# A change to a kernel

A Trainium2 kernel in Tile. Each change is traced through the code before it is run; then its result is given, and at the end why.

## The inputs

From the reference program:

~~~python
D_MODEL = 1024
BATCH = 1
SEQ = 1024
DEPTH = 2
DEC_BATCH = 1
DEC_SEQ = 512
PAST_LEN = 128
GRID_W = 64
BLOCK = 128
EPS = 1e-6
ROPE_THETA = 10000.0
A_HEADS = 8
A_KV_HEADS = 2
A_HEAD_DIM = 64
A_GROUP = A_HEADS // A_KV_HEADS
A_WIDTH = A_HEADS * A_HEAD_DIM
A_KV_WIDTH = A_KV_HEADS * A_HEAD_DIM
B_HEADS = 4
B_KEY_DIM = 64
B_VAL_DIM = 128
RET_CHUNK = 128
B_QK_WIDTH = B_HEADS * B_KEY_DIM
B_V_WIDTH = B_HEADS * B_VAL_DIM
C_HEADS = 16
C_KV_HEADS = 2
C_HEAD_DIM = 64
C_GROUP = C_HEADS // C_KV_HEADS
C_WIDTH = C_HEADS * C_HEAD_DIM
C_KV_WIDTH = C_KV_HEADS * C_HEAD_DIM
WINDOW = 128
REL_BUCKETS = 32
REL_MAX_DIST = 128
AB_SPLITS = [A_WIDTH, A_KV_WIDTH, A_KV_WIDTH, A_WIDTH, B_QK_WIDTH, B_QK_WIDTH, B_V_WIDTH, B_V_WIDTH]
AB_IN = sum(AB_SPLITS)
AB_OUT = A_WIDTH + B_V_WIDTH
C_IN = 2 * C_WIDTH + 2 * C_KV_WIDTH
C_OUT = C_WIDTH
N_EVEN = (DEPTH + 1) // 2
N_ODD = DEPTH // 2
kernel_name = 'hybrid_axial_retention_window_encoder'
F32 = jnp.float32
def setup_inputs(seed: int = 0) -> dict:
    key = jax.random.key(seed)
    ks = jax.random.split(key, 12)
    nrm = jax.random.normal
    base_decay = np.log(-np.log(1.0 - 2.0 ** (-5.0 - np.arange(B_HEADS)))).astype(np.float32)
    return {
        'x_prompt': nrm(ks[0], (BATCH, SEQ, D_MODEL), F32),
        'x_sample': nrm(ks[1], (DEC_BATCH, DEC_SEQ, D_MODEL), F32),
        'norm_g': 1.0 + 0.02 * nrm(ks[2], (DEPTH, D_MODEL), F32),
        'w_in_ab': nrm(ks[3], (N_EVEN, D_MODEL, AB_IN), F32) * (D_MODEL ** -0.5),
        'qk_norm_a': 1.0 + 0.02 * nrm(ks[4], (N_EVEN, 2, A_HEAD_DIM), F32),
        'ret_decay': jnp.asarray(base_decay) + 0.05 * nrm(ks[5], (N_EVEN, 2, B_HEADS), F32),
        'w_out_ab': nrm(ks[6], (N_EVEN, AB_OUT, D_MODEL), F32) * (AB_OUT ** -0.5),
        'w_in_c': nrm(ks[7], (N_ODD, D_MODEL, C_IN), F32) * (D_MODEL ** -0.5),
        'sink_c': 0.5 * nrm(ks[8], (N_ODD, C_HEADS), F32),
        'w_out_c': nrm(ks[9], (N_ODD, C_OUT, D_MODEL), F32) * (C_OUT ** -0.5),
        'rel_bias': 0.5 * nrm(ks[10], (REL_BUCKETS, C_HEADS), F32),
        'final_norm': 1.0 + 0.02 * nrm(ks[11], (D_MODEL,), F32),
    }
def setup_inputs(seed=0):
    import zlib
    import numpy as np
    out = dict(_drawn_inputs(seed))
    spreads = {}
    factors = {'norm_g': 3.317, 'qk_norm_a': 8.0, 'sink_c': 64.0, 'final_norm': 8.002}
    for name, (base, spread) in spreads.items():
        noise = np.random.default_rng([zlib.crc32(name.encode()), seed]).standard_normal(out[name].shape)
        drawn = base * np.exp(spread * noise) if base else spread * noise
        out[name] = __import__('jax').numpy.asarray(drawn.astype(out[name].dtype))
    for name, factor in factors.items():
        out[name] = (out[name] * factor).astype(out[name].dtype)
    return out
~~~

## The kernel

This version passes the check below. Parts that the changes do not touch are left out, as marked.

~~~python
import numpy as np
import concourse.bass as bass
import concourse.tile as tile
from concourse import mybir
from concourse.masks import make_identity
from concourse._compat import with_exitstack
F32 = mybir.dt.float32
F32R = mybir.dt.float32r
BF16 = mybir.dt.bfloat16
AF = mybir.ActivationFunctionType
ALU = mybir.AluOpType
AX = mybir.AxisListType
PSUM = bass.MemoryType.PSUM
DRAM = bass.MemoryType.DRAM
P = 128
D = 1024
KT = D // P
NB = 12
SEQS = ((0, 8), (8, 12))
NG = 3
GB = 4
CW = 256
EPS = 1e-6
NEG = -1e30
@with_exitstack
def trunk_kernel(ctx, tc, x, wab, woab, wc, woc, gT, qkg, ret, sink, relb, fng,
                 ropeA, ropeB, dist, kdist, qdist, onehot, wmask, out):
    nc = tc.nc
    dma = nc.sync.dma_start
    const = ctx.enter_context(tc.tile_pool(name="const", bufs=1))
    xp = ctx.enter_context(tc.tile_pool(name="xp", bufs=1))
    wp = ctx.enter_context(tc.tile_pool(name="wp", bufs=1))
    st = ctx.enter_context(tc.tile_pool(name="st", bufs=1))
    wk = ctx.enter_context(tc.tile_pool(name="wk", bufs=1))
    pp = ctx.enter_context(tc.tile_pool(name="pp", bufs=1, space=PSUM))
    dr = ctx.enter_context(tc.tile_pool(name="dr", bufs=1, space=DRAM))
    BUFS = dict(E=12, S4=3, S2=3, H=4, Q=6, T=3, O=2)
    SIZE = dict(E=512, S4=1024, S2=512, H=512, Q=512, T=512, O=512)
    def buf(tag, name, n=None, dt=F32):
        t = wk.tile([P, SIZE[tag]], dt, tag=tag, name=name, bufs=BUFS[tag])
        return t if n is None else t[:, :n]
    def ps_s(name):
        return pp.tile([P, 1024], F32, tag="s", name=name, bufs=2)
    def ps_t(name):
        return pp.tile([P, 512], F32, tag="tr", name=name, bufs=2)
    def ps_p(name):
        return pp.tile([P, 512], F32, tag="pj", name=name, bufs=2)
    def small(name, n, bufs=2):
        return st.tile([P, n], F32, tag=name, name=name, bufs=bufs)
    def mm(ps, lhsT, rhs, start, stop):
        nc.tensor.matmul(ps, lhsT=lhsT, rhs=rhs, start=start, stop=stop)
    def bcast(ap, n):
        return bass.AP(ap.tensor, ap.offset, [[0, P], [1, n]])
    def rstd_of(ss, n, width, tag, bufs=2):
        ms = small(tag + "m", width, bufs)
        nc.vector.tensor_scalar(ms, ss, 1.0 / n, EPS, ALU.mult, ALU.add)
        r = small(tag + "r", width, bufs)
        nc.gpsimd.tensor_tensor(r, ms, nhalf[:, :width], ALU.pow)
        return r
    def scale_pool(o, i, s):
        nc.gpsimd.tensor_scalar(o, i, s, 1.0, ALU.mult, ALU.mult)
    def split(hi, lo, src, scale):
        if scale is None:
            nc.scalar.activation(hi, src, AF.Copy)
            nc.vector.tensor_tensor(lo, src, hi.bitcast(F32), ALU.subtract)
        else:
            nc.scalar.activation(hi, src, AF.Copy, scale=scale)
            nc.vector.scalar_tensor_tensor(lo, src, scale, hi.bitcast(F32), ALU.mult, ALU.subtract)
    X = {}
    def split_x(src, k, t, scale):
        for s in "hl":
            X[s, k, t] = xp.tile([P, 512], F32R, tag=f"x{s}{k}{t}", name=f"x{s}{k}{t}")
        split(X["h", k, t], X["l", k, t], src, scale)
    def load_w(arr, c, tag):
        ts = []
        for i in range(KT // 2):
            raw = wp.tile([P, 2 * CW], F32, tag="wraw", name="wraw", bufs=2)
            dma(out=raw, in_=arr[c, :, 2 * i:2 * i + 2, :].rearrange("p k n -> p (k n)"))
            w = wp.tile([P, 2, 2 * CW], F32R, tag=tag, name=tag, bufs=4)
            nc.gpsimd.tensor_scalar(w[:, 0, :], raw, 1.0, 1.0, ALU.mult, ALU.mult)
            nc.gpsimd.tensor_tensor(w[:, 1, :], raw, w[:, 0, :].bitcast(F32), ALU.subtract)
            ts.append(w)
        def get(s, k, a=0, n=CW):
            o = (k % 2) * CW + a
            return ts[k // 2][:, s, o:o + n]
        return get
    def proj_tm(ps, w, b):
        t, o = b // GB, (b % GB) * P
        for k in range(KT):
            xh, xl = X["h", k, t][:, o:o + P], X["l", k, t][:, o:o + P]
            mm(ps, xh, w(0, k), k == 0, False)
            mm(ps, xh, w(1, k), False, False)
            mm(ps, xl, w(0, k), False, k == KT - 1)
    def proj_pair(w, b, name):
        ps = ps_p(name)
# ... lines 96 to 106 stand in the diff
        ss = small(tag, 1, bufs)
        junk = buf("O", "junk", src.shape[-1])
        nc.scalar.activation(junk, src, AF.Square, accum_out=ss)
        return ss
    def block_rstd(halves):
        s0, s1 = (sumsq(h, f"ss{i}") for i, h in enumerate(halves))
        ss = small("ssum", 1, 4)
        nc.vector.tensor_tensor(ss, s0, s1, ALU.add)
        return rstd_of(ss, D, 1, "nx", 4)
    def to_x(blocks, t, layer):
        for k in range(KT):
            ps = ps_t("trx")
            for j in range(GB):
                transpose(ps[:, j * P:(j + 1) * P], blocks[j][k // 4][:, (k % 4) * P:(k % 4 + 1) * P])
            split_x(ps, k, t, g_sb[:, layer * KT + k:layer * KT + k + 1])
    def load_block(src, name):
        hs = []
        for i in range(2):
            h = buf("E", f"{name}{i}")
# ... lines 126 to 152 stand in the diff
            dma(out=o, in_=od[k][t])
            g = buf("H", "mg")
            dma(out=g, in_=gd[k][t])
            m = buf("H", "mm")
            nc.gpsimd.tensor_tensor(m, o, g, ALU.mult)
            split_x(m, k, t, 0.5)
        x1 = [load_block(res(t * GB + j), "xr") for j in range(GB)]
        for c in range(4):
            w = load_w(warr, c, "wg" if c % 2 else "w")
            for j in range(0, GB, 2):
                ps = proj_pair(w, t * GB + j, "pso")
                for i in range(2):
                    sl = x1[j + i][c // 2][:, (c % 2) * CW:(c % 2 + 1) * CW]
                    nc.vector.tensor_tensor(sl, ps[:, i * CW:(i + 1) * CW], sl, ALU.add)
        finish(t, x1)
    def scratch(name):
        return [[dr.tile([P, 512], F32, name=f"{name}{k}{t}")[:] for t in range(NG)] for k in range(KT)]
    o_ab, g_ab, o_c, g_c = scratch("oab"), scratch("gab"), scratch("oc"), scratch("gc")
    x1_d = [dr.tile([P, D], F32, name=f"x1d{b}")[:] for b in range(NB)]
    q_d = [[dr.tile([P, 512], F32, name=f"qd{g}_{b}")[:] for b in range(NB)] for g in range(2)]
    brow_d = dr.tile([16, 512], F32, name="browd")[:]
    btab_d = dr.tile([16, P, 512], F32, name="btabd")[:]
    sp_d = {(n, i): dr.tile([P, 1024 if i == 0 else 512], F32, name=f"sp{n}{i}")[:]
            for n in ("ak", "av", "ch", "cl", "cv") for i in range(2)}
    ident = const.tile([P, P], F32, name="ident")
    make_identity(nc, ident)
    nhalf = const.tile([P, 16], F32, name="nhalf")
    nc.vector.memset(nhalf, -0.5)
    g_sb = const.tile([P, 2 * KT], F32, name="g_sb")
    lg = const.tile([P, 8], F32, name="lg")
    kdec = const.tile([P, 8], F32, name="kdec")
    cdec = const.tile([P, 8], F32, name="cdec")
    sink_s = const.tile([P, 16], F32, name="sink_s")
    def start_group(t):
        blocks = [load_block(x[t * GB + j], "xb") for j in range(GB)]
        if t == 0:
            dma(out=g_sb, in_=gT)
        for hs in blocks:
            r = block_rstd(hs)
            for h in hs:
                scale_pool(h, h, r)
        to_x(blocks, t, 0)
    w_next = load_w(wab, 0, "wg")
    start_group(0)
    dma(out=lg, in_=bcast(ret, 8))
    nc.scalar.activation(lg, lg, AF.Exp)
    nc.vector.tensor_scalar(lg, lg, -1.0, None, ALU.mult)
    kd_s = small("kd_s", 8, 1)
    dma(out=kd_s, in_=kdist)
    nc.vector.tensor_tensor(kdec, kd_s, lg, ALU.mult)
    nc.scalar.activation(kdec, kdec, AF.Exp)
    nc.scalar.activation(cdec, lg, AF.Exp, scale=float(P))
    dma(out=sink_s, in_=bcast(sink, 16))
    ropeb = buf("S4", "ropeb").rearrange("p (f b d) -> p f b d", f=2, b=8)
    dma(out=ropeb, in_=ropeB)
    dist_s = buf("T", "dist_s", 256).rearrange("p (a i) -> p a i", a=2)
    dma(out=dist_s, in_=dist)
    qd_s = buf("T", "qd_s", 256).rearrange("p (a i) -> p a i", a=2)
    dma(out=qd_s, in_=qdist)
    mrel = buf("S2", "mrel").rearrange("p (h i) -> p h i", h=4)
    qdec = buf("S4", "qdec").rearrange("p (h a i) -> p h a i", h=4, a=2)
    for h in range(4):
        nc.vector.tensor_scalar(mrel[:, h], dist_s[:, 0], lg[:, h:h + 1], None, ALU.mult)
        nc.vector.scalar_tensor_tensor(mrel[:, h], dist_s[:, 1], lg[:, 4 + h:5 + h], mrel[:, h], ALU.mult, ALU.add)
        nc.scalar.activation(mrel[:, h], mrel[:, h], AF.Exp)
        for i in range(2):
            nc.scalar.activation(qdec[:, h, i], qd_s[:, i], AF.Exp, scale=lg[:, 4 * i + h:4 * i + h + 1])
    start_group(1)
    start_group(2)
    oh = buf("H", "oh")
    dma(out=oh[:32], in_=onehot)
    rb = small("rb", 16, 1)
    dma(out=rb[:32], in_=relb)
    wm = buf("H", "wm")
    dma(out=wm[:16], in_=wmask)
    pb = ps_p("pb")
    mm(pb[:16], rb[:32], oh[:32], True, True)
    nc.vector.tensor_tensor(wm[:16], pb[:16], wm[:16], ALU.add)
    dma(out=brow_d, in_=wm[:16])
    dma(out=btab_d, in_=bass.AP(brow_d.tensor, brow_d.offset, [[512, 16], [0, P], [1, 512]]))
    def v4(t):
        return t.rearrange("p (b i) -> p b i", b=GB)
    def retention(h, w, b0, b1):
        n = b1 - b0
        stt = buf("S4" if n == 8 else "S2", "stt").rearrange("p (b e) -> p b e", e=P)
        nc.gpsimd.memset(stt[0:64, 0, :], 0.0)
        nc.gpsimd.memset(stt[64:128, n - 1, :], 0.0)
        kv = ps_s("kv").rearrange("p (b e) -> p b e", e=P)
        parts = list(range(0, n, GB))
        tiles = []
        for i0 in parts:
            zs = []
            ta, tb = v4(buf("T", "ta")), v4(buf("T", "tb"))
            for j in range(0, GB, 2):
                ps = proj_pair(w, b0 + i0 + j, "psb")
                z = buf("E", "z")
                nc.scalar.activation(z, ps, AF.Copy)
                z = z.rearrange("p (b d) -> p b d", b=2)
                zs.append(z)
                cosb, sinb = (ropeb[:, f, i0 + j:i0 + j + 2, :] for f in range(2))
                for i in range(2):
                    zi = z[:, :, i * 64:(i + 1) * 64]
                    nc.vector.tensor_tensor(ta[:, j:j + 2, i * 64:i * 64 + 64], zi, cosb, ALU.mult)
                    for f in range(2):
                        nc.gpsimd.tensor_tensor(
                            tb[:, j:j + 2, i * 64 + f * 32:i * 64 + f * 32 + 32], zi[:, :, (1 - f) * 32:(2 - f) * 32],
                            sinb[:, :, f * 32:f * 32 + 32], ALU.mult)
            vs = [zs[j // 2][:, j % 2, 128:256] for j in range(GB)]
            qk = v4(buf("Q", "qk"))
            nc.vector.tensor_tensor(qk, ta, tb, ALU.add)
            kfb = v4(buf("Q", "kfb"))
            for i in range(2):
                nc.vector.tensor_scalar(kfb[:, :, i * 64:i * 64 + 64], qk[:, :, 64:128],
                                        kdec[:, 4 * i + h:4 * i + h + 1], 0.125, ALU.mult, ALU.mult)
            pt = v4(ps_t("ptq"))
            for j in range(GB):
                transpose(pt[:, j, :], qk[:, j, :])
            qT, kT = v4(buf("H", "qT"))[:64], v4(buf("H", "kT"))[:64]
            nc.scalar.activation(qT, pt[0:64], AF.Copy)
            nc.scalar.activation(kT, pt[64:128], AF.Copy)
            qfb = v4(buf("Q", "qfb"))
            for i in range(2):
                nc.vector.tensor_tensor(qfb[64 * i:64 * i + 64], qT,
                                        qdec[:64, h, i, :].unsqueeze(1).to_broadcast([64, GB, P]), ALU.mult)
            pss = v4(ps_t("pss"))
            for j in range(GB):
                mm(kv[:, i0 + j, :], kfb[:, j, :], vs[j], True, True)
                mm(pss[:, j, :], kT[:, j, :], qT[:, j, :], True, True)
            sT = v4(buf("E", "sT"))
            nc.vector.scalar_tensor_tensor(sT, pss, 0.125, mrel[:, h].unsqueeze(1).to_broadcast([P, GB, P]),
                                           ALU.mult, ALU.mult)
            tiles.append((vs, qfb, sT))
        for i in range(n - 1):
            nc.vector.scalar_tensor_tensor(stt[0:64, i + 1, :], stt[0:64, i, :], cdec[0:64, h:h + 1],
                                           kv[0:64, i, :], ALU.mult, ALU.add)
            j = n - 1 - i
            nc.vector.scalar_tensor_tensor(stt[64:128, j - 1, :], stt[64:128, j, :], cdec[64:128, 4 + h:5 + h],
                                           kv[64:128, j, :], ALU.mult, ALU.add)
        for i0, (vs, qfb, sT) in zip(parts, tiles):
            po = ps_t("po")
            pov = v4(po)
            for j in range(GB):
                mm(pov[:, j, :], sT[:, j, :], vs[j], True, False)
                mm(pov[:, j, :], qfb[:, j, :], stt[:, i0 + j, :], False, True)
            sq = buf("O", "sq")
            nc.scalar.activation(sq, po, AF.Square)
            ss = small("ssb", GB)
            nc.vector.tensor_reduce(ss, v4(sq), AX.X, ALU.add)
            r = rstd_of(ss, P, GB, "rb")
            on = v4(buf("O", "on"))
            nc.vector.tensor_tensor(on, pov, r.unsqueeze(2).to_broadcast([P, GB, P]), ALU.mult)
            pt = ps_t("pto")
            for j in range(GB):
                transpose(v4(pt)[:, j, :], on[:, j, :])
            oT = buf("H", "oT")
            nc.scalar.activation(oT, pt, AF.Copy)
            dma(out=o_ab[4 + h][(b0 + i0) // GB], in_=oT)
    for h in range(4):
        w = w_next
        w_next = load_w(wab, h + 1, "wg" if h % 2 else "w")
        for (b0, b1) in SEQS:
            retention(h, w, b0, b1)
    ropes = buf("S4", "ropes").rearrange("p (f b d) -> p f b d", f=2, b=8)
    dma(out=ropes, in_=ropeA)
    qkg_s = buf("S2", "qkg_s", 256).rearrange("p (a f d) -> p a f d", a=2, f=2)
    dma(out=qkg_s.rearrange("p a f d -> p (a f d)"), in_=bcast(qkg, 256))
    nc.vector.tensor_scalar(qkg_s[:, 0], qkg_s[:, 0], 0.125, None, ALU.mult)
    rq, rk = (buf("S4", n).rearrange("p (f b d) -> p f b d", f=2, b=8) for n in ("rq", "rk"))
    for i, r_ in enumerate((rq, rk)):
        for f in range(2):
            nc.vector.tensor_tensor(r_[:, f], ropes[:, f],
                                    qkg_s[:, i, f, :].unsqueeze(1).to_broadcast([P, 8, 64]), ALU.mult)
    def rope_norm(z, tb, nh, pos, tab, outs):
        z, tb = (a.rearrange("p (b h d) -> p b h d", b=2, h=nh) for a in (z, tb))
        nc.scalar.activation(tb, z, AF.Square)
        ss = small(f"ssa{nh}", 2 * nh)
        nc.vector.tensor_reduce(ss.rearrange("p (b h) -> p b h", b=2), tb, AX.X, ALU.add)
        r = rstd_of(ss, 64, 2 * nh, f"ra{nh}").rearrange("p (b h) -> p b h", b=2)
        nc.vector.tensor_tensor(z, z, r.unsqueeze(3).to_broadcast([P, 2, nh, 64]), ALU.mult)
        cosb, sinb = tab[:, 0, pos:pos + 2, :], tab[:, 1, pos:pos + 2, :]
        for f in range(2):
            nc.gpsimd.tensor_tensor(
                tb[:, :, :, f * 32:f * 32 + 32], z[:, :, :, (1 - f) * 32:(2 - f) * 32],
                sinb[:, :, f * 32:f * 32 + 32].unsqueeze(2).to_broadcast([P, 2, nh, 32]), ALU.mult)
        nc.vector.tensor_tensor(z, z, cosb.unsqueeze(2).to_broadcast([P, 2, nh, 64]), ALU.mult)
        for j in range(2):
            for o in outs(j):
                nc.vector.tensor_tensor(o, z[:, j], tb[:, j], ALU.add)
    def seq_tiles(dt, *names):
        return [[buf("S4", n + "0", None, dt), buf("S2", n + "1", None, dt)] for n in names]
    def at(pair, b):
        return pair[0][:, b * P:(b + 1) * P] if b < 8 else pair[1][:, (b - 8) * P:(b - 7) * P]
    def group(pair, t):
        return pair[0][:, t * 512:(t + 1) * 512] if t < 2 else pair[1]
    def spill(pair, name):
        for i in range(2):
            dma(out=sp_d[name, i], in_=pair[i].bitcast(F32))
    def unspill(pair, name, i):
        nc.gpsimd.dma_start(out=pair[i], in_=sp_d[name, i])
    wkv = w_next
    kv_raw = []
    wq0 = load_w(wab, 5, "w")
    for p in range(NB // 2):
        b = 2 * p
        ps = proj_pair(wkv, b, "pskv").rearrange("p (b c) -> p b c", b=2)
        kr = buf("E", "kr")
        z = buf("E", "zk", 256)
        zv = kr[:, 256:512].rearrange("p (b d) -> p b d", b=2)
        krv = kr[:, 0:256].rearrange("p (b h d) -> p b h d", b=2, h=2)
        nc.scalar.activation(z.rearrange("p (b d) -> p b d", b=2), ps[:, :, 0:128], AF.Copy)
        nc.scalar.activation(zv, ps[:, :, 128:256], AF.Copy)
        tb = buf("T", "tbk", 256)
        rope_norm(z, tb, 2, b % 8, rk, lambda j: [krv[:, j]])
        kv_raw.append((krv, kr[:, 256:512].rearrange("p (b h d) -> p b h d", b=2, h=2)))
    def q_chunk(g, w):
        for p in range(NB // 2):
            b = 2 * p
            ps = proj_pair(w, b, "psq")
            z = buf("E", "zq")
            nc.scalar.activation(z, ps, AF.Copy)
            tb = buf("T", "tbq")
            qd = [buf("Q", "qdw").rearrange("p (h c d) -> p h c d", h=4, c=2) for _ in range(2)]
            rope_norm(z, tb, 4, b % 8, rq, lambda j: [qd[j][:, :, c, :] for c in range(2)])
            for j in range(2):
                dma(out=q_d[g][b + j], in_=qd[j].rearrange("p h c d -> p (h c d)"))
    q_chunk(0, wq0)
    wq1 = load_w(wab, 6, "w")
    q_chunk(1, wq1)
    for i in (1, 0):
        K, V = seq_tiles(F32R, "K", "V")
        for t in range(NG):
            pt = ps_t("ptk")
            for j in range(GB):
                krv, zv = kv_raw[(t * GB + j) // 2]
                transpose(pt[0:64, j * P:(j + 1) * P], krv[:, j % 2, i, :])
                vb = at(V, t * GB + j)
                nc.scalar.activation(vb[:, 0:64], zv[:, j % 2, i, :], AF.Copy)
                nc.vector.tensor_tensor(vb[:, 64:128], zv[:, j % 2, i, :], vb[:, 0:64].bitcast(F32), ALU.subtract)
            kk = group(K, t)
            split(kk[0:64], kk[64:128], pt[0:64], None)
# ... lines 393 to 421 stand in the diff
        for h in range(4):
# ... lines 423 to 428 stand in the diff
        for h in range(4):
            s = ps_s("s")
            for c in range(nh):
# ... lines 432 to 437 stand in the diff
                nc.scalar.activation(eh[c], s[:, c * 512:(c + 1) * 512], AF.Exp, bias=nm[:, h:h + 1],
                                     accum_out=l[:, h, c:c + 1])
            if nh == 2:
                nc.vector.tensor_tensor(rl[:, h:h + 1], l[:, h, 0:1], l[:, h, 1:2], ALU.add)
                nc.vector.reciprocal(rl[:, h:h + 1], rl[:, h:h + 1])
            else:
                nc.vector.reciprocal(rl[:, h:h + 1], l[:, h, 0:1])
# ... lines 445 to 462 stand in the diff
            for i in range(2):
                dma(out=x1_d[t * GB + j][:, i * 512:(i + 1) * 512], in_=hs[i])
            r = block_rstd(hs)
            for h in hs:
                scale_pool(h, h, r)
        to_x(x1, t, 1)
    for t in range(NG):
        out_proj(t, woab, lambda b: x[b], o_ab, g_ab, fin_ab)
    wkv = load_w(wc, 0, "w")
    kd_raw = []
    for p in range(NB // 2):
        ps = proj_pair(wkv, 2 * p, "pskv").rearrange("p (b c) -> p b c", b=2)
        kd = buf("E", "kd").rearrange("p (b h c d) -> p b h c d", b=2, h=2, c=2)
        vr = buf("Q", "vr", 256).rearrange("p (b h d) -> p b h d", b=2, h=2)
        for j in range(2):
            nc.scalar.activation(kd[:, j], ps[:, j, 0:128].rearrange("p (h d) -> p h d", h=2).unsqueeze(2)
# ... lines 479 to 485 stand in the diff
            pt = ps_t("ptk")
            for j in range(GB):
                b = t * GB + j
                kd, vr = kd_raw[b // 2]
                transpose(pt[:, j * P:(j + 1) * P], kd[:, b % 2, i].rearrange("p c d -> p (c d)"))
                vb = at(V, b)
                nc.scalar.activation(vb[:, 0:64], vr[:, b % 2, i, :], AF.Copy)
                nc.vector.tensor_tensor(vb[:, 64:128], vr[:, b % 2, i, :], vb[:, 0:64].bitcast(F32), ALU.subtract)
            split(group(KH, t), group(KL, t), pt, None)
        if i == 1:
# ... lines 496 to 510 stand in the diff
        bo = (k0 - b + 1) * P
        mx, nm, l, se, rl = (small(n, 4) for n in ("mxc", "nmc", "lc", "sec", "rlc"))
        es = [buf("E", "ec", 384) for h in range(4)]
        i = 0 if b < 8 else 1
        rr = slice((k0 - 8 * i) * P, (k1 - 8 * i) * P)
        for h in range(4):
# ... lines 517 to 560 stand in the diff
        for j, hs in enumerate(x2):
            r = block_rstd(hs)
            for i, h in enumerate(hs):
                nc.vector.scalar_tensor_tensor(h, h, r, fn[:, i * 512:(i + 1) * 512], ALU.mult, ALU.mult)
                dma(out=out[t * GB + j][:, i * 512:(i + 1) * 512], in_=h)
    for t in range(NG):
        out_proj(t, woc, lambda b: x1_d[b], o_c, g_c, fin_c)
def _constants():
    perm = np.concatenate([np.arange(0, 64, 2), np.arange(1, 64, 2)])
    f16 = (10000.0 ** (-np.arange(16) / 16)).astype(np.float32)
    f32 = (10000.0 ** (-np.arange(32) / 32)).astype(np.float32)
    pos = np.arange(1024)
    angA = np.concatenate([(pos // 64).astype(np.float32)[:, None] * f16,
                           (pos % 64).astype(np.float32)[:, None] * f16], axis=1)
    angB = pos.astype(np.float32)[:, None] * f32
    def table(a):
        a = a.astype(np.float64)
        c, s = np.cos(a), np.sin(a)
        t = np.stack([np.concatenate([c, c], 1), np.concatenate([-s, s], 1)]).astype(np.float32)
        return np.ascontiguousarray(t.reshape(2, 8, P, 64).transpose(2, 0, 1, 3))
    i = np.arange(P)
    dist = np.stack([np.maximum(i[None, :] - i[:, None], 0), np.maximum(i[:, None] - i[None, :], 0)], 1)
    kdist = np.stack([127 - i] * 4 + [i] * 4, 1)
    qdist = np.broadcast_to(np.stack([i + 1, P - i]), (P, 2, P))
    rel = np.arange(512) - 255
# ... lines 586 to 592 left out
    return perm, dict(ropeA=table(angA), ropeB=table(angB), dist=f(dist), kdist=f(kdist), qdist=f(qdist),
                      onehot=f(onehot), wmask=f(wmask))
def _chunks(w, cols):
    w = w[:, cols] if cols is not None else w
    n = w.shape[1] // CW
    return np.ascontiguousarray(w.reshape(KT, P, n, CW).transpose(2, 1, 0, 3))
def kernel(x_prompt, x_sample, norm_g, w_in_ab, qk_norm_a, ret_decay, w_out_ab, w_in_c, sink_c, w_out_c,
           rel_bias, final_norm):
    import concourse.bacc as bacc
    from concourse.bass_utils import run_bass_kernel_spmd
    A = np.asarray
    perm, consts = _constants()
    r = np.arange
    qa, ka, va, ga, qb, kb, vb, gb = 0, 512, 640, 768, 1280, 1536, 1792, 2304
    cols = []
    for h in range(4):
        cols += [qb + 64 * h + perm, kb + 64 * h + perm, vb + 128 * h + r(128)]
# ... lines 610 to 617 left out
    inputs = dict(
        x=np.concatenate([A(x_prompt)[0], A(x_sample)[0]], axis=0).reshape(NB, P, D),
        wab=_chunks(A(w_in_ab)[0], cols),
        woab=_chunks(A(w_out_ab)[0], None),
        wc=_chunks(A(w_in_c)[0], colc),
        woc=_chunks(A(w_out_c)[0], None),
        gT=np.ascontiguousarray(A(norm_g).reshape(2, KT, P).transpose(2, 0, 1).reshape(P, 2 * KT)),
# ... lines 625 to 628 left out
        fng=np.ascontiguousarray(A(final_norm).reshape(1, D)),
# ... lines 630 to 633 left out
    for name in ["x", "wab", "woab", "wc", "woc", "gT", "qkg", "ret", "sink", "relb", "fng",
# ... lines 635 to 638 left out
    args.append(nc.dram_tensor("out_y", (NB, P, D), F32, kind="ExternalOutput").ap())
    with tile.TileContext(nc, schedule_with_timeline_sim=True) as tc:
        trunk_kernel(tc, *args)
    res = run_bass_kernel_spmd(nc, [arrays], core_ids=[0])
    y = res.results[0]["out_y"].reshape(NB * P, D)
    return y[None, :1024].copy(), y[None, 1024:].copy()
~~~

## The check

Each version is built for the chip and then run in the instruction-level simulator with its race detector on. The run must end, and the outputs must be finite and agree with the reference within bounds. A version can fail by a data race, a semaphore race, a deadlock, NaN or inf, wrong values, a read of memory that it has not written, or a refusal by the build. The simulator fills memory that was never written with NaN and refuses most reads of bytes that still belong to an earlier tile. Tile gives a tile its slot at its first write; tiles of one tag take their slots in the order in which the code first writes them, while other ready work may be reordered; a deadlock over slots is found when the kernel is built. The race detector takes semaphore waits and drains, with what follows from them, as order. Queue order serves between TensorE's matmuls and transposes, except in the row-tile case below; on another engine it does not order a compute instruction's write after an earlier compute instruction's read, whatever the distance. It also counts as data races, when nothing orders them, two engines on one PSUM bank and 32-partition quadrant, reads included; two matmuls from different row tiles of one tiling mode into one bank and quadrant; and two Pool instructions in which different Q7 cores both read or both write the same 16 partitions, the cores being counted from each operand's start partition. A wait on an engine's compute instruction covers its earlier compute instructions. Most reads of SBUF or PSUM bytes last written under another tensor's name are refused, padding included.

## Change 1, to the kernel above

~~~diff
--- before.py
+++ after.py
@@ -96,11 +96,10 @@
         for j in range(2):
             proj_tm(ps[:, j * CW:(j + 1) * CW], w, b + j)
         return ps
-    def proj_fm(ps, w, a, t):
-        for k in range(KT):
-            mm(ps, w(0, k, a, P), X["h", k, t], k == 0, False)
-            mm(ps, w(0, k, a, P), X["l", k, t], False, False)
-            mm(ps, w(1, k, a, P), X["h", k, t], False, k == KT - 1)
+    def proj_fm_k(ps, w, a, t, k):
+        mm(ps, w(0, k, a, P), X["h", k, t], k == 0, False)
+        mm(ps, w(0, k, a, P), X["l", k, t], False, False)
+        mm(ps, w(1, k, a, P), X["h", k, t], False, k == KT - 1)
     def transpose(o, i):
         nc.tensor.transpose(o, i, ident)
     def sumsq(src, tag, bufs=12):
@@ -126,27 +125,35 @@
             dma(out=h, in_=src[:, i * 512:(i + 1) * 512])
             hs.append(h)
         return hs
-    def gate_unit(w, j, k, t, gd):
+    def gate_pieces(w, j, k, t, gd):
         ps = ps_p("psg")
-        proj_fm(ps, w, j * P, t)
+        for kk in range(KT):
+            proj_fm_k(ps, w, j * P, t, kk)
+            if kk < KT - 1:
+                yield
         th = buf("T", "th")
         nc.scalar.activation(th, ps, AF.Tanh, scale=0.5)
         g = buf("T", "gg")
         nc.vector.scalar_tensor_tensor(g, th, 1.0, ps, ALU.add, ALU.mult)
         dma(out=gd[k][t], in_=g)
-    class Gates:
-        def __init__(self, warr, c0, gd):
-            self.todo = [(c, j, t) for c in range(4) for t in range(NG) for j in range(2)]
-            self.warr, self.c0, self.gd, self.w = warr, c0, gd, {}
-        def step(self):
-            if self.todo:
-                c, j, t = self.todo.pop(0)
-                if c not in self.w:
-                    self.w[c] = load_w(self.warr, self.c0 + c, "wg")
-                gate_unit(self.w[c], j, 2 * c + j, t, self.gd)
+        yield
+    def gate_stream(warr, c0, gd):
+        for c in range(4):
+            w = load_w(warr, c0 + c, "wg")
+            for t in range(NG):
+                for j in range(2):
+                    yield from gate_pieces(w, j, 2 * c + j, t, gd)
+    class Fill:
+        def __init__(self, gen, total, steps):
+            self.gen, self.rate, self.acc = gen, total / steps, 0.0
+        def step(self, n=1.0):
+            self.acc += self.rate * n
+            while self.acc >= 1.0:
+                self.acc -= 1.0
+                next(self.gen, None)
         def rest(self):
-            while self.todo:
-                self.step()
+            for _ in self.gen:
+                pass
     def out_proj(t, warr, res, od, gd, finish):
         for k in range(KT):
             o = buf("T", "mo")
@@ -393,29 +400,68 @@
         if i == 1:
             spill(K, "ak")
             spill(V, "av")
-    def pv_heads(eget, nkb, vget, od, k0, t, j):
-        po = ps_p("po")
-        for kb in range(nkb):
+    class Back:
+        def __init__(self, eget, n, vget, od, k0, t, j):
+            self.n, self.eget, self.vget, self.od, self.k0, self.t, self.j = n, eget, vget, od, k0, t, j
+            self.e = {}
+            self.po = None
+        def T(self, kb):
             pt = ps_t("pte")
             for h in range(4):
-                transpose(pt[:, h * P:(h + 1) * P], eget(h, kb))
-            eh, el = buf("H", "eh", None, F32R), buf("H", "el", None, F32R)
+                transpose(pt[:, h * P:(h + 1) * P], self.eget(h, kb))
+            self.e[kb] = eh, el = buf("H", "eh", None, F32R), buf("H", "el", None, F32R)
             split(eh, el, pt, None)
-            mm(po, vget(kb), eh, kb == 0, False)
-            mm(po, vget(kb), el, False, kb == nkb - 1)
-        lo = buf("O", "olo")[:64].rearrange("p (h q) -> p h q", h=4)
-        nc.scalar.activation(lo, po[64:128].rearrange("p (h q) -> p h q", h=4), AF.Copy)
-        oT = buf("O", "oT", 256).rearrange("p (a q) -> p a q", a=2)
-        pov = po[0:64].rearrange("p (a c q) -> p a c q", a=2, c=2)
-        lov = lo.rearrange("p (a c) q -> p a c q", c=2)
-        for c in range(2):
-            nc.vector.tensor_tensor(oT[64 * c:64 * c + 64], pov[:, :, c, :], lov[:, :, c, :], ALU.add)
-        for a in range(2):
-            dma(out=od[k0 + a][t][:, j * P:(j + 1) * P], in_=oT[:, a, :])
-    def attn_a(g, b):
-        t, j = b // GB, b % GB
-        s0, s1 = (0, 8) if b < 8 else (8, 12)
-        nh = (s1 - s0) // GB
+        def PV(self, kb):
+            if kb == 0:
+                self.po = ps_p("po")
+            po = self.po
+            eh, el = self.e[kb]
+            mm(po, self.vget(kb), eh, kb == 0, False)
+            mm(po, self.vget(kb), el, False, kb == self.n - 1)
+            if kb < self.n - 1:
+                return
+            lo = buf("O", "olo")[:64].rearrange("p (h q) -> p h q", h=4)
+            nc.scalar.activation(lo, po[64:128].rearrange("p (h q) -> p h q", h=4), AF.Copy)
+            oT = buf("O", "oT", 256).rearrange("p (a q) -> p a q", a=2)
+            pov = po[0:64].rearrange("p (a c q) -> p a c q", a=2, c=2)
+            lov = lo.rearrange("p (a c) q -> p a c q", c=2)
+            for c in range(2):
+                nc.vector.tensor_tensor(oT[64 * c:64 * c + 64], pov[:, :, c, :], lov[:, :, c, :], ALU.add)
+            for a in range(2):
+                dma(out=self.od[self.k0 + a][self.t][:, self.j * P:(self.j + 1) * P], in_=oT[:, a, :])
+    def pipeline(units, prep, front, plan, fill):
+        ctx_p, pend, back = {}, [], None
+        ctx_p[0] = prep(units[0])
+        for i in range(len(units) + 1):
+            gen = front(units[i], ctx_p.pop(i)) if i < len(units) else iter(())
+            res = {}
+            def advance(n):
+                for _ in range(n):
+                    try:
+                        next(gen)
+                    except StopIteration as e:
+                        if e.value is not None:
+                            res["back"] = e.value
+                        return
+            if back is None:
+                advance(1000)
+                ctx_p[1] = prep(units[1])
+            else:
+                for kb in range(back.n):
+                    back.T(kb)
+                    advance(plan(back.n, kb))
+                    if kb == back.n // 2 and i + 1 < len(units):
+                        ctx_p[i + 1] = prep(units[i + 1])
+                    fill.step()
+                    for f in pend:
+                        f()
+                    pend = [lambda bk=back, kb=kb: bk.PV(kb)]
+                advance(1000)
+            back = res.get("back")
+        for f in pend:
+            f()
+    def prep_a(u):
+        g, b = u
         qd = buf("Q", "qd")
         dma(out=qd, in_=q_d[g][b])
         pt = ps_t("ptq")
@@ -423,6 +469,20 @@
             transpose(pt[:, h * P:(h + 1) * P], qd[:, h * P:(h + 1) * P])
         qh, ql = buf("Q", "qh", None, F32R), buf("Q", "ql", None, F32R)
         split(qh, ql, pt, None)
+        return qh, ql
+    kv_a = {0: (K, V)}
+    def front_a(u, ctx):
+        g, b = u
+        qh, ql = ctx
+        t, j = b // GB, b % GB
+        s0, s1 = (0, 8) if b < 8 else (8, 12)
+        nh = (s1 - s0) // GB
+        if g not in kv_a:
+            kv_a[g] = seq_tiles(F32R, "K", "V")
+            for i in range(2):
+                unspill(kv_a[g][0], "ak", i)
+                unspill(kv_a[g][1], "av", i)
+        K, V = kv_a[g]
         nm, rl = small("nma", 4), small("rla", 4)
         l = small("la", 8).rearrange("p (h c) -> p h c", h=4)
         es = []
@@ -432,6 +492,8 @@
                 kk = group(K, s0 // GB + c)
                 mm(s[:, c * 512:(c + 1) * 512], qh[:, h * P:(h + 1) * P], kk, True, False)
                 mm(s[:, c * 512:(c + 1) * 512], ql[:, h * P:(h + 1) * P], kk, False, True)
+                if c < nh - 1:
+                    yield
             nc.vector.tensor_reduce(nm[:, h:h + 1], s[:, :nh * 512], AX.X, ALU.max, negate=True)
             eh = [buf("E", "e") for c in range(nh)]
             for c in range(nh):
@@ -445,18 +507,12 @@
             for c in range(nh):
                 scale_pool(eh[c], eh[c], rl[:, h:h + 1])
             es.append(eh)
-        pv_heads(lambda h, kb: es[h][kb // 4][:, (kb % 4) * P:(kb % 4 + 1) * P], s1 - s0,
-                 lambda kb: at(V, s0 + kb), o_ab, 2 * g, t, j)
-    gates = Gates(wab, 7, g_ab)
-    for g in range(2):
-        if g == 1:
-            K, V = seq_tiles(F32R, "K", "V")
-            for i in range(2):
-                unspill(K, "ak", i)
-                unspill(V, "av", i)
-        for b in range(NB):
-            attn_a(g, b)
-            gates.step()
+            yield
+        return Back(lambda h, kb: es[h][kb // 4][:, (kb % 4) * P:(kb % 4 + 1) * P], s1 - s0,
+                    lambda kb: at(V, s0 + kb), o_ab, 2 * g, t, j)
+    PLAN = {8: [2, 1, 1, 2, 1, 1, 0, 0], 4: [3, 2, 2, 1], 3: [3, 1, 0], 2: [3, 1]}
+    gates = Fill(gate_stream(wab, 7, g_ab), 192, 2 * (8 * 8 + 4 * 4))
+    pipeline([(g, b) for g in range(2) for b in range(NB)], prep_a, front_a, lambda n, kb: PLAN[n][kb], gates)
     gates.rest()
     def fin_ab(t, x1):
         for j, hs in enumerate(x1):
@@ -479,7 +535,6 @@
                                  .to_broadcast([P, 2, 2, 64]), AF.Copy)
         nc.scalar.activation(vr.rearrange("p b h d -> p b (h d)"), ps[:, :, 128:256], AF.Copy)
         kd_raw.append((kd, vr))
-    wq = load_w(wc, 1, "w")
     for i in (1, 0):
         KH, KL, V = seq_tiles(F32R, "KH", "KL", "V")
         for t in range(NG):
@@ -496,15 +551,54 @@
             spill(KH, "ch")
             spill(KL, "cl")
             spill(V, "cv")
-    def q_unit(w, j, t, qst):
+    def q_pieces(w, j, t, qst):
         ps = ps_p("psq")
-        proj_fm(ps, w, j * P, t)
+        for k in range(KT):
+            proj_fm_k(ps, w, j * P, t, k)
+            if k < KT - 1:
+                yield
         for e in range(2):
             r0, r1 = 64 * e, 64 - 64 * e
             q = qst[2 * j + e]
             split(q[r0:r0 + 64], q[r1:r1 + 64], ps[r0:r0 + 64], 0.125)
-    def attn_c(c, b, qst, bias):
+        yield
+    kv_c = {0: (KH, KL, V)}
+    qs = {}
+    bias_c = {}
+    def fill_c():
+        gen = gate_stream(wc, 5, g_c)
+        for c in range(4):
+            w = load_w(wc, 1 + c, "w")
+            for t in range(NG):
+                qs[c, t] = [buf("Q", f"qs{h}", None, F32R) for h in range(4)]
+                for j in range(2):
+                    yield from q_pieces(w, j, t, qs[c, t])
+                if (c, t) != (0, 0):
+                    for _ in range(16):
+                        next(gen, None)
+                        yield
+        for _ in gen:
+            yield
+    fillc = Fill(fill_c(), 16 * 24 - 16, 4 * 34)
+    def prep_c(u):
+        c, b = u
+        if c not in bias_c:
+            bias_c[c] = [buf("E", "bias", 384) for h in range(4)]
+            for h in range(4):
+                dma(out=bias_c[c][h], in_=bass.AP(btab_d.tensor, btab_d.offset + (4 * c + h) * P * 512 + 127,
+                                                  [[511, P], [1, 384]]))
+        if c // 2 not in kv_c:
+            kv_c[c // 2] = seq_tiles(F32R, "KH", "KL", "V")
+            for i in range(2):
+                for x_, n in zip(kv_c[c // 2], ("ch", "cl", "cv")):
+                    unspill(x_, n, i)
+    def front_c(u, ctx):
+        c, b = u
         t, j = b // GB, b % GB
+        while (c, t) not in qs:
+            next(fillc.gen)
+        KH, KL, V = kv_c[c // 2]
+        bias = bias_c[c]
         s0, s1 = (0, 8) if b < 8 else (8, 12)
         k0, k1 = max(b - 1, s0), min(b + 2, s1)
         nk = (k1 - k0) * P
@@ -517,44 +611,29 @@
             if h % 2 == 0:
                 s2 = ps_s("sc")
             s = s2[:, (h % 2) * 512:(h % 2) * 512 + nk]
-            q = qst[h][:, j * P:(j + 1) * P]
+            q = qs[c, t][h][:, j * P:(j + 1) * P]
             mm(s, q, KH[i][:, rr], True, False)
             mm(s, q, KL[i][:, rr], False, True)
             nc.vector.tensor_tensor_reduce(es[h][:, :nk], s, bias[h][:, bo:bo + nk], 1.0,
                                            sink_s[:, 4 * c + h:4 * c + h + 1], ALU.add, ALU.max, mx[:, h:h + 1])
-        nc.vector.tensor_scalar(nm, mx, -1.0, None, ALU.mult)
-        for h in range(4):
-            nc.scalar.activation(es[h][:, :nk], es[h][:, :nk], AF.Exp, bias=nm[:, h:h + 1], accum_out=l[:, h:h + 1])
-        nc.vector.tensor_tensor(se, sink_s[:, 4 * c:4 * c + 4], nm, ALU.add)
-        nc.scalar.activation(se, se, AF.Exp)
-        nc.vector.tensor_tensor(l, l, se, ALU.add)
-        nc.vector.reciprocal(rl, l)
-        for h in range(4):
-            scale_pool(es[h][:, :nk], es[h][:, :nk], rl[:, h:h + 1])
-        pv_heads(lambda h, kb: es[h][:, kb * P:(kb + 1) * P], k1 - k0, lambda kb: at(V, k0 + kb), o_c, 2 * c, t, j)
-    gates = Gates(wc, 5, g_c)
-    for c in range(4):
-        if c > 0:
-            wq = load_w(wc, 1 + c, "w")
-        if c == 2:
-            KH, KL, V = seq_tiles(F32R, "KH", "KL", "V")
-            for i in range(2):
-                unspill(KH, "ch", i)
-                unspill(KL, "cl", i)
-                unspill(V, "cv", i)
-        bias = [buf("E", "bias", 384) for h in range(4)]
-        for h in range(4):
-            dma(out=bias[h], in_=bass.AP(btab_d.tensor, btab_d.offset + (4 * c + h) * P * 512 + 127,
-                                         [[511, P], [1, 384]]))
-        for t in range(NG):
-            qst = [buf("Q", f"qs{h}", None, F32R) for h in range(4)]
-            for j in range(2):
-                q_unit(wq, j, t, qst)
-            for j in range(GB):
-                attn_c(c, t * GB + j, qst, bias)
-                if j % 2:
-                    gates.step()
-    gates.rest()
+            if h % 2:
+                p = slice(h - 1, h + 1)
+                nc.vector.tensor_scalar(nm[:, p], mx[:, p], -1.0, None, ALU.mult)
+                for a in (h - 1, h):
+                    nc.scalar.activation(es[a][:, :nk], es[a][:, :nk], AF.Exp, bias=nm[:, a:a + 1],
+                                         accum_out=l[:, a:a + 1])
+                nc.vector.tensor_tensor(se[:, p], sink_s[:, 4 * c + h - 1:4 * c + h + 1], nm[:, p], ALU.add)
+                nc.scalar.activation(se[:, p], se[:, p], AF.Exp)
+                nc.vector.tensor_tensor(l[:, p], l[:, p], se[:, p], ALU.add)
+                nc.vector.reciprocal(rl[:, p], l[:, p])
+                for a in (h - 1, h):
+                    scale_pool(es[a][:, :nk], es[a][:, :nk], rl[:, a:a + 1])
+            yield
+        return Back(lambda h, kb: es[h][:, kb * P:(kb + 1) * P], k1 - k0, lambda kb: at(V, k0 + kb), o_c, 2 * c, t, j)
+    for _ in range(16):
+        next(fillc.gen)
+    pipeline([(c, b) for c in range(4) for b in range(NB)], prep_c, front_c, lambda n, kb: PLAN[n][kb], fillc)
+    fillc.rest()
     fn = buf("S4", "fn")
     dma(out=fn, in_=bcast(fng, D))
     def fin_c(t, x2):
~~~

### Trace

1. The diff by hunk.
 - `proj_fm` becomes `proj_fm_k`, one k at a time, same three matmuls per k.
 - `Gates` becomes `gate_pieces`, `gate_stream` and `Fill`: generators that hold a "pj" PSUM tile across yields; tags T, wg and wraw as before.
 - `pv_heads` becomes `Back` with `T` (tags "tr", H) and `PV` ("pj", O); `pipeline` overlaps the back of one unit with the front of the next.
 - `prep_a` and `front_a`: Q (qd, qh, ql), E (es), "s" PSUM, and K/V in S4 and S2 through `kv_a`.
 - `PLAN` and `Fill(..., 192, 160)`.
 - Section C: the early `wq` load goes; `q_pieces`, `fill_c` (dict `qs`, Q tiles), `prep_c` (bias in E, unspills), `front_c`, and softmax in head pairs.

2. Matmul flags. `proj_fm_k` sets start at `k == 0` on the first matmul only, and stop at the last. psg sits alone in a "pj" tile of 512 fp32, one whole bank, so matmuls for other tiles between pieces do not clear its bits. The Trainium skill (PSUM page) makes the zero region the output's bank, so the interleaving closes.

3. Control flow of `pipeline`. At i=0 `advance(1000)` exhausts the front and stores `res["back"]`. A later `advance` on a finished generator gives value None, which leaves `res` alone. `prep` falls at kb 4, 2, 1 or 1 for n = 8, 4, 3, 2, once each, so `ctx_p.pop(i)` finds its key. The last round uses `iter(())`, and the trailing `pend` runs the final PV.

4. E slots in A (12). Does the overlap need 16? Back of an 8-block unit holds 8. `PLAN[8]` = [2,1,1,2,1,1,0,0]; a head takes two advances. After kb=0 head 0 adds 2 (10); after kb=2 head 1 adds 2 (12). T(3) is emitted before the advance at kb=3 and is the last reader of the four c=0 tiles, so head 2 takes two of these and head 3 at kb=5 the other two. Exactly 12. From b=7 to b=8, 8+4 fits, and from (0,11) to (1,0), 4+8 fits.

5. H, Q, "pj" in A. H: T(kb) writes a pair while the pair of kb-1 awaits PV; PV(kb-1) is emitted before T(kb+1), so 4 suffice. Q: qh and ql of unit i plus three of unit i+1 make 5 of 6. "pj": one psg in progress and one po, 2 of 2; each next one follows its predecessor's readers in the code.

6. K/V switch at (1,0). S4 holds old K0 and V0, whose last readers are at b=7; the new K0 takes the third slot and V0 a released one. New K1 takes the third S2 slot, and new V1 takes old K1's slot, last read by front (0,11), which is already emitted. No cycle.

7. A's fill count. 24 units of 7+1 yields are 192, and steps are 2·(64+16) = 160. `gates.rest()` drains any remainder.

8. E slots in C. Bias 4, back es 4, front es 4: 12. At (c+1,0) `prep_c` runs with back (c,10), n=3, kb=1; `PLAN[3]` = [3,1,0] has advanced all four heads of (c,11), so the old bias has no reader left to emit. New bias takes its slots. Closes.

9. S4/S2 at c=2. All three slots of each are taken. Old KH1 and KL1 are last read by front (1,11), but old V1 by PV of (1,11), emitted later. The new V1 unspill waits for that PV, and that PV needs no S2 tile written later, so no cycle arises.

10. Who writes `qs[c,t]` before `front_c` reads it? `fill_c` runs `qs[c, t] = [buf("Q", ...) ...]` and only then yields through `q_pieces`. The guard is `while (c, t) not in qs: next(fillc.gen)`. The key therefore exists before any of the tiles is written: the guard tests the declaration, not the splits. Only the pace of the fill protects the reads.

11. The pieces. `q_pieces` gives 8 yields per j; the splits run on the eighth. j=0 writes tiles 0 and 1, j=1 writes tiles 2 and 3. The 16 `next` calls before the pipeline finish (0,0). After it every block m = 3c+t takes 16 q pieces and 16 gate pieces, so tiles 0 and 1 of block m exist after piece 32(m−1)+8, and tiles 2 and 3 after piece 32(m−1)+16.

12. The pace. `Fill(fill_c(), 16 * 24 - 16, 4 * 34)` gives 368/136 = 2.706 pieces per step. The real steps per c are the sum of n over b = 0..11: 2,3,3,3,3,3,3,2 and 2,3,3,2, which is 32, not 34. So the fill runs slower than the consumption, by about 5.4 pieces per c.

13. By hand, pieces done when the front of block m starts. Front of unit 4m starts at iteration 4m, after the steps of backs 0..4m−2 and before that round's first `fill.step()`.
 - m=1: backs 0..2, 8 steps, 21 pieces; 16 needed. Good.
 - m=2: backs 0..6, 20 steps, 54 pieces; 48 needed. Good.
 - m=3, (1,0): backs 0..10, 30 steps, 81 pieces; 80 needed. Good by one.
 - m=4, (1,1): backs 0..14, 32+8 = 40 steps, 108 pieces; 112 needed. Short by four.

14. m=4 in detail. 108 pieces are 96 + 12: j=0 is complete (104), so tiles 0 and 1 of `qs[1,1]` are written. j=1 has done four k values into psq and has not split. Unit 16 is (1, b=4); its back is b=3 with n=3. At kb=0 `advance(plan(3, 0))` advances 3: heads 0, 1 and 2 run. Head 2 executes `q = qs[c, t][h][:, j * P:(j + 1) * P]` and two matmuls from `qs[1,1][2]`, which no traced instruction has written. `(1, 1) in qs` has held since piece 97, so the guard does not pull the fill along. The first `fill.step()` of this round comes after the advance, and reaches only piece 110.

15. Can anything repair the order? Tile builds dependencies from trace order, so the later split becomes a write after that read, not its producer. The tile gets its slot at its first write, so the read has no data under that name on any schedule. The lag grows: m=12−1=11, (3,2), has 96+20 = 116 steps, 313 pieces, against 336 needed; its tiles are not even started at piece 320, so there the guard pulls one piece and then reads unwritten tiles 0, 1 and 2.

16. Remaining places. Pairwise softmax on `mx[:, p]`, `nm`, `se`, `l` covers both heads after `h % 2`, and both were reduced before. `rl` and `scale_pool` follow. These close.

17. Weighing. The slot budgets and the A section hold. The fault in step 14 is fixed by arithmetic and independent of scheduling: the stationary operand of head 2 at (1, b=4) is read before it is written. The forecast is a refusal for a read of unwritten memory. How the builder treats a slotless read is not shown; a build stop is the lesser possibility.

Verdict before the run: it reads memory that it has not written, or goes out of bounds (chance of passing: 4 in 100).

### Result

The version read memory that it had not written, or went out of bounds.

~~~text
RuntimeError: Attempt to read data for sbuf tensor qs2_12860 (id: 2021) accessed memory that's potentially conflicting with
  - qs0_12392 (line 40, id: 1939)
~~~

## Trying a fix

Steps 10 and 14 found it: the message's `qs2_12860` is a `qs2` tile that head 2 read unwritten, its bytes still those of `qs0_12392`. The guard must test completed splits, so `fill_c` should publish the key after both `q_pieces` calls; a corrected pace alone would guarantee nothing.

~~~diff
--- before.py
+++ after.py
@@ -571,7 +571,8 @@
             w = load_w(wc, 1 + c, "w")
             for t in range(NG):
-                qs[c, t] = [buf("Q", f"qs{h}", None, F32R) for h in range(4)]
+                qst = [buf("Q", f"qs{h}", None, F32R) for h in range(4)]
                 for j in range(2):
-                    yield from q_pieces(w, j, t, qs[c, t])
+                    yield from q_pieces(w, j, t, qst)
+                qs[c, t] = qst
                 if (c, t) != (0, 0):
                     for _ in range(16):
~~~

The guard now pulls the fill until all four splits are traced, plus one piece to publish the key. Those pieces use one "pj" tile at a time beside the open `po`. Six Q slots suffice: the next block's tiles 2 and 3 replace tiles 0 and 1 after their last heads. The remaining risk is a fault elsewhere in section C, above all the bias or K/V switch, or a race reported only now; passing is likely. Chance of passing: 82 in 100.

The patched version passed the check.

The patched version passes: the cure is confirmed in the check, and it was not run on a chip. It cures the fault, since the key now appears only after all four splits of a set are traced. The overlapping pipeline stays, but late sets are pulled in a burst of four or five pieces at a block's start, so the spread is no longer quite even. The count `4 * 34` could be mended too, to `4 * 32`, the real number of steps. The guard would still be needed: by that pace alone, 72 steps give 207 pieces at (2,1), where 208 are needed.

## Why change 1 failed

The check's refusal of bytes that belong to an earlier tile decides the case; the missing order comes from the code. In the first kernel, both `q_unit` calls preceded `attn_c`, so every split was traced before a head read it. A chip would be harmed: the matmul is traced before its producer, so nothing makes it wait for q (not run).

The trace in hindsight. The forecast was right, by the real cause. Steps 10, 13 and 14 decided it, and the counts of step 13 hold.

Step 12 is false in "slower than the consumption, by about 5.4 pieces per c": 32 steps supply 86.6 pieces and three sets take 96, so the gap is 9.4; 5.4 is only the gap between 34 and 32 steps.

Step 15 is false in "313 pieces" and "the guard pulls one piece". In the failing version the guard would already have pulled 3 at (3,0), from 254 to 257, and 5 at (3,1), from 284 to 289. So (3,2) would start at 321, with its key present and no piece pulled; its tiles would still be unwritten.

The result settles step 17's doubt: the refusal came at a read, not as a build stop. The patched version's pass shows no second fault behind it.

To carry over. When a producer becomes a paced generator, a guard that tests the last write of the tile, rather than its declaration, puts the writes before the reads at any pace. Without such a guard, count the producer's pieces against the consumer's real steps at each block start.
